# RWKV and block-attention hybrid layer with gated merge and residual output

A Trainium2 kernel in Tile, and a series of changes to it. Each change is traced through the code, then its result is given.

The kernel normalises 256 tokens of width 2048, projects them through `w_in`, runs an RWKV branch and a softmax attention branch, gates and merges both, and adds the output projection to `x`. Weights stream through `raw` tiles; each half is split into `hi` and `lo` parts in F32R, and PE adds three products per block in PSUM. `run_jobs(2)` prepares two jobs ahead of the matmuls, and each `run` ends in `pump()`, which advances the `urgent` generators and the first generator of `queue` by one step. Branch work lives mostly in single-slot SBUF tags that are reused again and again, with four `pm` and four `ps` slots in PSUM. Tracked tile accesses supply the semaphores, while `drain` with a mark fixes where a chunk needs earlier side work to be finished.

## The inputs

The reference program's inputs, by name, type and shape:

~~~text
x: float32 [1, 256, 2048]
norm_w: float32 [1, 2048]
w_in: float32 [1, 2048, 12416]
mu_r: float32 [1, 1024]
mu_k: float32 [1, 1024]
mu_v: float32 [1, 1024]
mu_w: float32 [1, 64]
mu_a: float32 [1, 64]
w0: float32 [1, 1024]
w_decay_up: float32 [1, 64, 1024]
a0: float32 [1, 1024]
w_iclr_up: float32 [1, 64, 1024]
k_k: float32 [1, 1024]
k_a: float32 [1, 1024]
r_k: float32 [1, 1024]
gn_w: float32 [1, 1024]
gn_b: float32 [1, 1024]
q_norm_w: float32 [1, 64]
k_norm_w: float32 [1, 64]
w_proj_rwkv: float32 [1, 1024, 2048]
w_proj_moba: float32 [1, 1024, 2048]
w_out: float32 [1, 2048, 2048]
~~~

## The kernel

This version passes the check below.

~~~python
import math
from contextlib import ExitStack
import concourse.bass as bass
import concourse.tile as tile
from concourse import mybir
from concourse.masks import make_identity
from concourse._compat import with_exitstack
F32 = mybir.dt.float32
F32R = mybir.dt.float32r
BF16 = mybir.dt.bfloat16
U8 = mybir.dt.uint8
AF = mybir.ActivationFunctionType
ALU = mybir.AluOpType
AX = mybir.AxisListType
P = 128
D = 2048
S = 256
KT = D // P
IN_COLS = 12416
GN_EPS = 64e-5
RMS_EPS = 1e-6
LAM = math.exp(-0.5)
C_R, C_K, C_V, C_ZA, C_WD = 0, 1024, 2048, 3072, 4096
C_Q, C_KQ, C_VQ, C_ZB = 4224, 5248, 6272, 7296
C_GA, C_GB = 8320, 10368
PV_NORM, PV_MUR, PV_MUK, PV_MUV, PV_W0, PV_A0 = 0, 16, 24, 32, 40, 48
PV_KK, PV_KA, PV_RK, PV_GW, PV_GB = 56, 64, 72, 80, 88
PV_MUWA, PV_QN, PV_KN, PV_N = 96, 97, 98, 99
@with_exitstack
def tile_hybrid_block(ctx: ExitStack, tc: tile.TileContext, x, pv, wdu, wau,
                      w_in, w_pr, w_pm, w_out, out):
    nc = tc.nc
    act, dve, pool, pe, sp = nc.scalar, nc.vector, nc.gpsimd, nc.tensor, nc.sync
    cp = ctx.enter_context(tc.tile_pool(name="cp", bufs=1))
    wp = ctx.enter_context(tc.tile_pool(name="wp", bufs=2))
    sb = ctx.enter_context(tc.tile_pool(name="sb", bufs=1))
    dp = ctx.enter_context(tc.tile_pool(name="dp", bufs=1, space=bass.MemoryType.DRAM))
    pm = ctx.enter_context(tc.tile_pool(name="pm", bufs=4, space=bass.MemoryType.PSUM))
    psd = ctx.enter_context(tc.tile_pool(name="psd", bufs=4, space=bass.MemoryType.PSUM))
    cnt = [0]
    def nm(s):
        cnt[0] += 1
        return f"{s}_{cnt[0]}"
    def T(tag, shape, dt=F32, bufs=1):
        return sb.tile(shape, dt, tag=tag, name=nm(tag), bufs=bufs)
    def PSM():
        return pm.tile([P, 512], F32, tag="pm", name=nm("pm"))
    def PSS():
        return psd.tile([P, 512], F32, tag="ps", name=nm("ps"))
    def C(name, shape, dt=F32):
        return cp.tile(shape, dt, tag=name, name=name)
    def f32(ap):
        return ap.bitcast(F32)
    xs = [[T(t, [P, 1024]) for t in row] for row in (("k", "cs"), ("a", "kk"))]
    def load_x(c0, c1):
        for t in range(2):
            sp.dma_start(xs[t][c0 // 1024][:, c0 % 1024:(c1 - 1) % 1024 + 1],
                         x[t * P:(t + 1) * P, c0:c1])
    load_x(0, 512)
    epsr = C("epsr", [P, 1])
    pool.memset(epsr, RMS_EPS)
    ident = C("ident", [P, P])
    make_identity(nc, ident)
    PV = C("pv", [P, PV_N])
    pool.dma_start(PV, pv)
    warm = C("warm", [P, 1])
    act.activation(warm, epsr, AF.Sqrt)
    epsg = C("epsg", [P, 1])
    pool.memset(epsg, GN_EPS)
    m2 = C("m2", [P, 2, 64], U8)
    mq = C("mq", [P, 2, P], U8)
    mtmp = T("LL1", [P, 3, P])
    mone = T("sg", [P, P])
    pool.memset(mone, 1.0)
    for i, (step, op) in enumerate(((1, ALU.is_gt), (1, ALU.is_ge), (-1, ALU.is_ge))):
        pool.affine_select(mtmp[:, i, :], mone, pattern=[[step, P]], compare_op=op, fill=0.0, base=0,
                           channel_multiplier=-step)
    for i in range(2):
        for p in range(2):
            sl = slice(64 * p, 64 * p + 64)
            dve.tensor_copy(m2[sl, i, :], mtmp[sl, i, sl])
    dve.tensor_copy(mq[:, 1, :], mtmp[:, 2, :])
    dve.tensor_copy(mq[:, 0, :], mone)
    bones = C("bones", [P, P], F32R)
    pool.memset(mone, 0.0)
    pool.memset(mone[0:64, 0:64], 1.0)
    pool.memset(mone[64:128, 64:128], 1.0)
    dve.tensor_copy(bones, mone)
    sel2 = C("sel2", [P, 2])
    pool.memset(sel2, 0.0)
    pool.memset(sel2[0:64, 0:1], 1.0)
    pool.memset(sel2[64:128, 1:2], 1.0)
    rst = C("rst", [P, 16, 65], BF16)
    pool.memset(rst, 1.0)
    pool.memset(rst[:, :, 0:1], 0.0)
    omu = C("omu", [P, 25])
    dve.tensor_scalar(omu[:, 0:24], PV[:, PV_MUR:PV_MUR + 24], -1.0, 1.0, ALU.mult, ALU.add)
    dve.tensor_scalar(omu[:, 24:25], PV[:, PV_MUWA:PV_MUWA + 1], -1.0, 1.0, ALU.mult, ALU.add)
    LL = [T(f"LL{p}", [P, 4, 4, 2, 64]) for p in range(2)]
    X64 = T("X64", [P, 16, 64])
    for ap in (LL[0], LL[1], X64):
        pool.memset(ap, 0.0)
    xh = C("xh", [P, KT, S], F32R)
    xl = C("xl", [P, KT, S], F32R)
    ssx = C("ssx", [P, 2, 2])
    rsx = C("rsx", [P, 2])
    rbc = C("rbc", [P, S])
    turned = {}
    def turn_x(*js):
        for j in js:
            turned[j] = pt = PSS()
            for t in range(2):
                for i in range(2):
                    k = 2 * j + i
                    pe.transpose(pt[:, i * S + t * P:i * S + (t + 1) * P],
                                 xs[t][k // 8][:, (k % 8) * P:(k % 8 + 1) * P], ident)
    def scale_hi(j, i):
        k = 2 * j + i
        act.activation(xh[:, k, :], turned[j][:, i * S:(i + 1) * S], AF.Identity,
                       scale=PV[:, PV_NORM + k:PV_NORM + k + 1])
    def scale_lo(j, i):
        k = 2 * j + i
        dve.scalar_tensor_tensor(xl[:, k, :], turned[j][:, i * S:(i + 1) * S],
                                 PV[:, PV_NORM + k:PV_NORM + k + 1], f32(xh[:, k, :]),
                                 ALU.mult, ALU.subtract)
    sqd = T("ep", [P, 1024])
    def square_x(t, hf):
        act.activation(sqd, xs[t][hf], AF.Square, accum_out=ssx[:, t, hf:hf + 1])
    def rms_x():
        dve.tensor_reduce(rsx, ssx, AX.X, ALU.add)
        act.activation(rsx, rsx, AF.Sqrt, bias=epsr, scale=1.0 / D)
        dve.reciprocal(rsx, rsx)
        pt = PSS()
        for t in range(2):
            pe.transpose(pt[:, t * P:(t + 1) * P], rsx[:, t:t + 1].to_broadcast([P, P]), ident)
        dve.tensor_copy(rbc, pt[:, 0:S])
    rbc2 = rbc.rearrange("p (o t) -> p o t", o=1).to_broadcast([P, 2, S])
    def normed(o, ps):
        dve.tensor_tensor(o.rearrange("p (f t) -> p f t", f=2), ps.rearrange("p (f t) -> p f t", f=2),
                          rbc2, ALU.mult)
    queue = []
    urgent = []
    done = set()
    def add_side(gen, mark=None):
        queue.append((gen, mark))
    def step(q):
        while q:
            gen, mark = q[0]
            try:
                next(gen)
                return
            except StopIteration:
                q.pop(0)
                if mark:
                    done.add(mark)
    def step_urgent():
        for gen in list(urgent):
            try:
                next(gen)
            except StopIteration:
                urgent.remove(gen)
    def pump():
        step_urgent()
        step(queue)
    def drain(mark=None):
        while (queue or urgent) and (mark is None or mark not in done):
            step_urgent()
            step(queue)
    jobs = []
    def split_hi(job, i=None):
        if not i:
            job["hi"] = wp.tile([P, 1024], F32R, tag="hi", name=nm("hi"), bufs=3)
            job["src"] = job["raw"][:, job["hf"] * 1024:(job["hf"] + 1) * 1024]
        c = slice(0, 1024) if i is None else slice(512 * i, 512 * i + 512)
        act.activation(job["hi"][:, c], job["src"][:, c], AF.Copy)
    def split_lo(job, i=None):
        if not i:
            job["lo"] = wp.tile([P, 1024], F32R, tag="lo", name=nm("lo"), bufs=3)
        c = slice(0, 1024) if i is None else slice(512 * i, 512 * i + 512)
        dve.tensor_tensor(job["lo"][:, c], job["src"][:, c], f32(job["hi"][:, c]), ALU.subtract)
    loads = []
    def emit_load(j):
        wsrc, r0, nk, c0, w = loads[j]["spec"]
        raw = wp.tile([P, 2048], F32, tag="raw", name=nm("raw"), bufs=2)
        loads[j]["raw"] = raw
        rv = raw.rearrange("p (k c) -> p k c", k=nk)
        cuts = (0, 1, 2, 4) if j == 0 else (0, 2, 4) if j < 3 else (0, nk)
        for ka, kb in zip(cuts, cuts[1:]):
            if j == 2 and ka:
                load_x(1536, 2048)
            sp.dma_start(rv[:, ka:kb, :],
                         wsrc[r0 + ka * P:r0 + kb * P, c0:c0 + w].rearrange("(k p) c -> p k c", p=P))
        if j < 2:
            load_x(*((512, 1024), (1024, 1536))[j])
    def chunk(wsrc, c0, w, kts, mm, post, pre=None, acc=None):
        nk = 2048 // w
        st = {}
        for b in range(kts // nk):
            ld = dict(spec=(wsrc, b * nk * P, nk, c0, w))
            loads.append(ld)
            for hf in range(2):
                jobs.append(dict(ld=len(loads) - 1, hf=hf, st=st, mm=mm, k0=b * nk + hf * nk // 2,
                                 nk=nk // 2, w=w, last=kts - 1, first=(b == 0 and hf == 0),
                                 end=(b == kts // nk - 1 and hf == 1), post=post, pre=pre))
    ordered = {mybir.EngineType.DVE, mybir.EngineType.Activation, mybir.EngineType.PE}
    def run_jobs(look):
        n = len(jobs)
        emitted = [0]
        def ensure(j):
            while emitted[0] <= j and emitted[0] < len(loads):
                emit_load(emitted[0])
                emitted[0] += 1
        def prep(i):
            jb = jobs[i]
            ensure(jb["ld"] + 1)
            jb["raw"] = loads[jb["ld"]]["raw"]
            if i >= KT // 2:
                split_hi(jb)
                split_lo(jb)
            elif i:
                split_hi(jb)
                scale_hi(i, 0)
                scale_hi(i, 1)
                split_lo(jb)
                scale_lo(i, 0)
                scale_lo(i, 1)
            else:
                for u in range(2):
                    split_hi(jb, u)
                    scale_hi(0, u)
                    split_lo(jb, u)
                    scale_lo(0, u)
        def run(i):
            jb = jobs[i]
            if jb["first"] and jb["pre"]:
                jb["pre"]()
            jb["mm"](jb)
            if jb["end"]:
                jb["post"](jb["st"])
            pump()
        wt = PSS()
        with tc.manual_schedule(engines=ordered):
            for _ in range(8):
                pe.transpose(wt[:, 0:P], ident, ident)
            for j, i, turns, sqs in ((None, 0, (0, 1), ()), (None, 1, (), ()), (0, 2, (2, 3), ()),
                                     (1, 3, (), ((0, 0), (1, 0))), (2, 4, (4, 5), ((0, 1), (1, 1))),
                                     (3, 5, (6, 7), ())):
                if j is not None:
                    run(j)
                turn_x(*turns)
                prep(i)
                for a in sqs:
                    square_x(*a)
        for i in range(6, n + look):
            if i < n:
                prep(i)
            if i == 6:
                rms_x()
            if i >= look:
                run(i - look)
    def mm_fm(mh, ml):
        def f(jb):
            st, w, nk = jb["st"], jb["w"], jb["nk"]
            nf = w // P
            if jb["first"]:
                st["ps"] = [PSM() for _ in range((nf + 1) // 2)]
            hi = jb["hi"].rearrange("p (k c) -> p k c", k=nk)
            lo = jb["lo"].rearrange("p (k c) -> p k c", k=nk)
            order = [(i, fi, (ps,)) for i, ps in ((0, 0), (0, 2), (0, 1), (1, 0), (1, 2), (1, 1)) for fi in range(nf)] if (
                jb is jobs[0]) else [(i, fi, (0, 1, 2)) for i in range(nk) for fi in range(nf)]
            for i, fi, passes in order:
                k = jb["k0"] + i
                o = st["ps"][fi // 2][:, (fi % 2) * S:(fi % 2 + 1) * S]
                cs = slice(fi * P, (fi + 1) * P)
                for ps in passes:
                    pe.matmul(o, (hi, hi, lo)[ps][:, i, cs], (mh, ml, mh)[ps](k),
                              start=(k == 0 and fi % 2 == 0 and ps == 0),
                              stop=(k == jb["last"] and ps == 2), skip_group_check=True)
        return f
    def mm_tm(sh, sl, cuts=((0, 0, 512), (1, 0, 512)), done=None):
        def f(jb):
            st, w, nk = jb["st"], jb["w"], jb["nk"]
            if jb["first"]:
                st["ps"] = [PSS() if i > 1 else PSM() for i in range(len(cuts))]
            hi = jb["hi"].rearrange("p (k c) -> p k c", k=nk)
            lo = jb["lo"].rearrange("p (k c) -> p k c", k=nk)
            order = [(i, q) for i in range(nk) for q in range(len(cuts))]
            for i, q in sorted(order, key=lambda e: e[1]) if jb is jobs[-1] else order:
                t, ca, cb = cuts[q]
                k = jb["k0"] + i
                o = st["ps"][q][:, 0:cb - ca]
                ts, cs, end = slice(t * P, (t + 1) * P), slice(ca, cb), k == jb["last"]
                pe.matmul(o, sh[:, k, ts], hi[:, i, cs], start=(k == 0), stop=False)
                pe.matmul(o, sh[:, k, ts], lo[:, i, cs], start=False, stop=False)
                pe.matmul(o, sl[:, k, ts], hi[:, i, cs], start=False, stop=end)
                if end and done:
                    done(o, t, ca, cb)
        return f
    fm_x = mm_fm(lambda k: xh[:, k, :], lambda k: xl[:, k, :])
    tm_x = mm_tm(xh, xl)
    R = [dict(), dict()]
    wa = C("wa", [P, S])
    xx = C("xx", [P, 4, S], F32R)
    def shift_post(key, tag, g, mu0, o0):
        def post(st):
            o = T(tag, [P, 4, S])
            for fi in range(4):
                if fi % 2 == 0:
                    tp = T("qsq", [P, 512])
                    normed(tp, st["ps"][fi // 2])
                ps = tp[:, (fi % 2) * S:(fi % 2 + 1) * S]
                col = 4 * g + fi
                act.activation(o[:, fi, :], ps, AF.Identity, scale=omu[:, o0 + col:o0 + col + 1])
                dve.scalar_tensor_tensor(o[:, fi, 1:S], ps[:, 0:S - 1],
                                         PV[:, mu0 + col:mu0 + col + 1], o[:, fi, 1:S],
                                         ALU.mult, ALU.add)
            R[g][key] = o
        return post
    def wa_post(st):
        ps = T("qsq", [P, S])
        dve.tensor_tensor(ps, st["ps"][0][:, 0:S], rbc, ALU.mult)
        act.activation(wa, ps, AF.Identity, scale=omu[:, 24:25])
        dve.scalar_tensor_tensor(wa[:, 1:S], ps[:, 0:S - 1], PV[:, PV_MUWA:PV_MUWA + 1],
                                 wa[:, 1:S], ALU.mult, ALU.add)
        act.activation(wa[0:64], wa[0:64], AF.Tanh)
        for i in range(2):
            src = wa[64 * i:64 * i + 64]
            for sl in (slice(0, 64), slice(64, 128)):
                act.activation(xx[sl, 2 * i, :], src, AF.Copy)
            for sl in (slice(0, 64), slice(64, 128)):
                dve.tensor_tensor(xx[sl, 2 * i + 1, :], src, f32(xx[64 * i:64 * i + 64, 2 * i, :]),
                                  ALU.subtract)
    def rsqrt_bc(n, eps_ap, scale):
        act.activation(n, n, AF.Sqrt, bias=eps_ap, scale=scale)
        dve.reciprocal(n, n)
    def head_sums(ps, parts, half):
        for i in range(2):
            fs = slice((2 * half + i) * S, (2 * half + i + 1) * S)
            for u in range(2):
                pe.matmul(ps[:, i * S:(i + 1) * S], bones, parts[u][:, fs], start=(u == 0),
                          stop=(u == 1))
    def rwkv_elem(g):
        r = R[g]
        lr = T("ep", [P, 2, 512])
        for i, src in enumerate((wdu, wau)):
            for sl in (slice(0, 64), slice(64, 128)):
                act.dma_start(lr[sl, i, :], src[:, g * 512:(g + 1) * 512])
        yield
        yield
        th = T("bk", [P, 2, 512], F32R)
        lw = T("lora", [P, 2, 512], F32R)
        act.activation(th[64:128], lr[64:128], AF.Copy)
        act.activation(lw[0:64], lr[0:64], AF.Copy)
        dve.tensor_tensor(lw[64:128], lr[64:128], f32(th[64:128]), ALU.subtract)
        yield
        sg = T("sg", [P, 4, 4, 65])
        a = T("a", [P, 4, S])
        pool.memset(sg[:, :, :, 0:1], 0.0)
        for half in range(2):
            pw, pa = PSS(), PSS()
            for i in range(2):
                fi = 2 * half + i
                col = 4 * g + fi
                fs = slice(fi * P, (fi + 1) * P)
                for j, ps in enumerate((pw, pa)):
                    o = ps[:, i * S:(i + 1) * S]
                    pe.matmul(o, lw[:, j, fs], xx[:, 2 * j, :], start=True, stop=False)
                    pe.matmul(o, lw[:, j, fs], xx[:, 2 * j + 1, :], start=False, stop=True)
                act.activation(sg[:, fi, :, 1:65],
                               pw[:, i * S:(i + 1) * S].rearrange("p (c t) -> p c t", c=4),
                               AF.Sigmoid, bias=PV[:, PV_W0 + col:PV_W0 + col + 1])
                act.activation(a[:, fi, :], pa[:, i * S:(i + 1) * S], AF.Sigmoid,
                               bias=PV[:, PV_A0 + col:PV_A0 + col + 1])
            yield
        cs = T("cs", [P, 16, 65])
        dve.tensor_tensor_scan(cs.rearrange("p a b -> p (a b)"), rst.rearrange("p a b -> p (a b)"),
                               sg.rearrange("p f c t -> p (f c t)"), 0.0, ALU.mult, ALU.add)
        yield
        cc = T("sg", [P, 16, 65])
        dve.tensor_tensor(cc, cs, cs[:, :, 32:33].to_broadcast([P, 16, 65]), ALU.subtract)
        yield
        ep = T("ep", [P, 4, 4, 65])
        em = T("cs", [P, 4, 4, 65])
        act.activation(ep.rearrange("p f c t -> p (f c) t"), cc, AF.Exp, scale=-LAM)
        act.activation(em.rearrange("p f c t -> p (f c) t"), cc, AF.Exp, scale=LAM)
        fac = T("fac", [P, 4, 3])
        dve.tensor_tensor(fac, ep[:, :, 0:3, 64], em[:, :, 1:4, 0], ALU.mult)
        r["fac"] = fac
        yield
        k = r["k"]
        kk = T("kk", [P, 4, S])
        sn = T("bk", [P, 2, 1024])
        sq = sn[:, 0, :].rearrange("p (f t) -> p f t", f=4)
        for fi in range(4):
            col = 4 * g + fi
            dve.tensor_scalar(kk[:, fi, :], k[:, fi, :], PV[:, PV_KK + col:PV_KK + col + 1], None,
                              ALU.mult)
        act.activation(sq, kk, AF.Square)
        yield
        pn = PSS()
        pn4 = pn[:, 0:16].rearrange("p (c f e) -> p c f e", c=2, f=4)
        for c in range(2):
            for fi in range(4):
                pe.matmul(pn4[:, c, fi, :], sq[:, fi, c * P:(c + 1) * P], sel2, start=True, stop=True)
        n = T("n", [P, 16])
        act.activation(n, pn[:, 0:16], AF.Sqrt)
        dve.tensor_scalar(n, n, 1e-12, None, ALU.max)
        dve.reciprocal(n, n)
        nx = sn[:, 1, :].rearrange("p (a b) -> p a b", b=64)
        dve.tensor_copy(nx, n.rearrange("p (a o) -> p a o", o=1).to_broadcast([P, 16, 64]))
        yield
        yield
        for half in range(2):
            pb = PSS()
            for i in range(2):
                fi = 2 * half + i
                for c in range(2):
                    pe.transpose(pb[:, i * S + c * P:i * S + (c + 1) * P],
                                 nx[:, c * 8 + 2 * fi:c * 8 + 2 * fi + 2, :].rearrange(
                                     "p a b -> p (a b)"), ident)
            v = kk[:, 2 * half:2 * half + 2, :].rearrange("p f t -> p (f t)")
            dve.tensor_tensor(v, v, pb, ALU.mult)
        yield
        ar = T("ar", [P, 4, 4, 2, 64])
        r["ar"], r["ep"] = ar, ep
        kk4 = kk.rearrange("p f (c t) -> p f c t", c=4)
        dve.tensor_tensor(ar[:, :, :, 0, :], kk4, ep[:, :, :, 0:64], ALU.mult)
        t1 = sq
        for fi in range(4):
            col = 4 * g + fi
            dve.tensor_scalar(t1[:, fi, :], a[:, fi, :], -1.0, PV[:, PV_KA + col:PV_KA + col + 1],
                              ALU.add, ALU.mult)
        yield
        dve.scalar_tensor_tensor(k, t1, 1.0, k, ALU.add, ALU.mult)
        yield
        dve.scalar_tensor_tensor(a, kk, -1.0, a, ALU.mult, ALU.mult)
        yield
        bk = T("bk", [P, 4, 4, 2, 64])
        r["bk"] = bk
        a4 = a.rearrange("p f (c t) -> p f c t", c=4)
        k4 = k.rearrange("p f (c t) -> p f c t", c=4)
        for p in range(2):
            sl = slice(64 * p, 64 * p + 64)
            dve.tensor_tensor(bk[sl, :, :, p, :], a4[sl], em[sl, :, :, 1:65], ALU.mult)
            pool.tensor_tensor(bk[sl, :, :, 1 - p, :], k4[sl], em[sl, :, :, 1:65], ALU.mult)
            yield
    def rwkv_r(g):
        r = R[g]
        rr, k, ep, ar, bk = r["r"], r["k"], r["ep"], r["ar"], r["bk"]
        dve.tensor_tensor(ar[:, :, :, 1, :], rr.rearrange("p f (c t) -> p f c t", c=4),
                          ep[:, :, :, 1:65], ALU.mult)
        yield
        for fi in range(4):
            col = 4 * g + fi
            dve.scalar_tensor_tensor(rr[:, fi, :], rr[:, fi, :], PV[:, PV_RK + col:PV_RK + col + 1],
                                     k[:, fi, :], ALU.mult, ALU.mult)
        yield
        rv = rr.rearrange("p f t -> p (f t)")
        rh, rl = T("a", [P, 1024], F32R), T("cs", [P, 1024], F32R)
        act.activation(rh, rv, AF.Copy)
        dve.tensor_tensor(rl, rv, f32(rh), ALU.subtract)
        r["rr"] = (rh, rl)
        yield
        for fi in range(4):
            pss = [PSS() for _ in range(2)]
            for c in range(4):
                for p in range(2):
                    sl = slice(64 * p, 64 * p + 64)
                    pe.matmul(pss[p][:, c * P:(c + 1) * P],
                              bk[sl, fi, c].rearrange("p a t -> p (a t)"),
                              ar[sl, fi, c].rearrange("p a t -> p (a t)"), start=True, stop=True)
            for p in range(2):
                dve.copy_predicated(
                    LL[p][:, fi].rearrange("p c a t -> p c (a t)"),
                    m2.rearrange("p a t -> p (a t)").rearrange("p (o t) -> p o t", o=1)
                    .to_broadcast([P, 4, P]),
                    pss[p].rearrange("p (c t) -> p c t", c=4))
            yield
        G = T("sg", [64, 32, 32])
        gd = dp.tile([4, 4, 4, 32, 32], F32, tag="gd", name=nm("gd"))
        for b in range(4):
            h = b % 2
            for fi in range(4):
                act.dma_start(gd[b, fi].rearrange("c s t -> s c t"),
                              LL[b // 2][32 * b:32 * b + 32, fi, :, 0, 32 * h:32 * h + 32])
        act.dma_start(G, gd.rearrange("b f c s t -> (b f c) s t"))
        Ti = T("kk", [64, 32, 32])
        pool.memset(Ti, 0.0)
        pool.memset(Ti.rearrange("p a b -> p (a b)")[:, 0:1024:33], 1.0)
        r["G"], r["Ti"] = G, Ti
    def inverse(g):
        r = R[g]
        G, Ti = r["G"], r["Ti"]
        for j in range(31):
            nt = 31 - j
            tmp = T("tmp", [64, 256], bufs=2)
            tv = tmp[:, 0:nt * (j + 1)].rearrange("p (t s) -> p t s", t=nt)
            gcol = G[:, j, j + 1:32].rearrange("p (t o) -> p t o", o=1)
            trow = Ti[:, j:j + 1, 0:j + 1]
            dve.tensor_tensor(tv, gcol.to_broadcast([64, nt, j + 1]),
                              trow.to_broadcast([64, nt, j + 1]), ALU.mult)
            dst = Ti[:, j + 1:32, 0:j + 1]
            dve.tensor_tensor(dst, dst, tv, ALU.add)
            if j % 2:
                yield
        td = dp.tile([4, 16, 32, 32], F32, tag="td", name=nm("td"))
        act.dma_start(td.rearrange("b h t s -> (b h) t s"), Ti)
        DB = T("cs", [P, 2, 16, 32])
        Dn = DB[:, 0]
        r["DB"] = DB
        for b in range(4):
            act.dma_start(Dn[32 * b:32 * b + 32], td[b].rearrange("h t s -> t h s"))
        for _ in range(5):
            yield
    def merge(g):
        r = R[g]
        Dn, BT = r["DB"][:, 0], r["DB"][:, 1]
        for b in range(4):
            dve.transpose(X64[32 * b:32 * b + 32, :, 32 * (b % 2):32 * (b % 2) + 32],
                          Dn[32 * b:32 * b + 32])
        yield
        part = [(i, slice(64 * i, 64 * i + 32), slice(64 * i + 32, 64 * i + 64)) for i in range(2)]
        pbt = [PSS() for _ in range(2)]
        for hc in range(16):
            for i, lo, hi in part:
                pe.matmul(pbt[i][hi, hc * 32:hc * 32 + 32], LL[i][lo, hc // 4, hc % 4, 0, 32:64],
                          Dn[lo, hc, :], start=True, stop=True)
        for i, lo, hi in part:
            act.activation(BT[hi].rearrange("p a b -> p (a b)"), pbt[i][hi, :], AF.Copy)
        yield
        px = [PSS() for _ in range(2)]
        for hc in range(16):
            for i, lo, hi in part:
                pe.matmul(px[i][lo, hc * 32:hc * 32 + 32], BT[hi, hc, :], X64[hi, hc, 32:64],
                          start=True, stop=True)
        for i, lo, hi in part:
            act.activation(X64[lo, :, 32:64], px[i][lo, :].rearrange("p (a b) -> p a b", b=32),
                           AF.Copy)
        yield
    yaT = C("yaT", [P, 8, S])
    def rwkv_tr(g):
        r = R[g]
        v, bk, rr = r["v"], r["bk"], r["r"]
        UV = T("UV", [P, 4, 2, 4, 64])
        BK = T("BK", [P, 3, 512])
        r["UV"], r["BK"] = UV, BK
        pool.memset(UV[0:64, :, 0], 0.0)
        pool.memset(UV[64:128, :, 1], 0.0)
        for cp_ in range(2):
            ps = PSS()
            for fi in range(4):
                pe.transpose(ps[:, fi * P:(fi + 1) * P], v[:, fi, cp_ * P:(cp_ + 1) * P], ident)
            p4 = ps.rearrange("q (f p e) -> q f p e", f=4, p=2)
            for cc in range(2):
                sl = slice(64 * cc, 64 * cc + 64)
                for p in range(2):
                    so = slice(64 - 64 * p, 128 - 64 * p)
                    act.activation(UV[so, 2 * cp_ + cc, p], p4[sl, :, p, :], AF.Copy)
            yield
        for half in range(2):
            ps = PSS()
            fs = slice(2 * half, 2 * half + 2)
            head_sums(ps, r["rr"], half)
            ya = yaT[:, 4 * g + 2 * half:4 * g + 2 * half + 2, :]
            dve.tensor_tensor(ya.rearrange("p f t -> p (f t)"),
                              v[:, fs, :].rearrange("p f t -> p (f t)"), ps, ALU.mult)
            for i in range(2):
                col = 4 * g + 2 * half + i
                dve.tensor_scalar(ya[:, i, :], ya[:, i, :], PV[:, PV_GB + col:PV_GB + col + 1], None,
                                  ALU.add)
            yield
        for c in range(3):
            ps = PSS()
            for fi in range(4):
                pe.transpose(ps[:, fi * P:(fi + 1) * P],
                             bk[:, fi, c].rearrange("p a t -> p (a t)"), ident)
            act.activation(BK[:, c, :], ps, AF.Copy)
            yield
    def zipped(a, b):
        live = [a, b]
        while live:
            for x in list(live):
                try:
                    next(x)
                except StopIteration:
                    live.remove(x)
            if live:
                yield
    def rwkv_mid(g):
        yield
        yield from zipped(inverse(g), rwkv_tr(g))
        yield from merge(g)
    def chunk_sums(ps, c0, c, which, UV, ar, St):
        for fi in range(4):
            for p in range(2):
                pe.matmul(ps[64 * p:64 * p + 64, c0 + 64 * fi:c0 + 64 * fi + 64],
                          LL[p][:, fi, c, which, :], UV[:, c, p, fi, :], start=(fi == 0),
                          stop=(c == 0), skip_group_check=True)
        if c:
            for fi in range(4):
                for p in range(2):
                    sl = slice(64 * p, 64 * p + 64)
                    pe.matmul(ps[sl, c0 + 64 * fi:c0 + 64 * fi + 64], ar[sl, fi, c, which, :],
                              St[sl, fi, :], start=False, stop=True, skip_group_check=True)
    def rwkv_v(g):
        r = R[g]
        ar, UV, BK, fac = r["ar"], r["UV"], r["BK"], r["fac"]
        heads = [(p, fi, slice(64 * p, 64 * p + 64), slice(64 * fi, 64 * fi + 64))
                 for fi in range(4) for p in range(2)]
        St = None
        for c in range(4):
            ps = PSS()
            Zs = T("Zs", [P, 256])
            chunk_sums(ps, 0, c, 0, UV, ar, St)
            act.activation(Zs, ps[:, 0:256], AF.Copy)
            yield
            ps = PSS()
            for p, fi, sl, cols in heads:
                pe.matmul(ps[sl, cols], X64[sl, fi * 4 + c, :], Zs[sl, cols], start=True, stop=True)
            for p in range(2):
                sl = slice(64 * p, 64 * p + 64)
                act.activation(UV[sl, c, p], ps[sl, 0:256].rearrange("q (f e) -> q f e", f=4),
                               AF.Copy)
            yield
            nSt = None
            if c < 3:
                ps = PSS()
                for p, fi, sl, cols in heads:
                    pe.matmul(ps[sl, cols], BK[:, c, fi * P + 64 * p:fi * P + 64 * p + 64],
                              UV[:, c, p, fi, :], start=True, stop=True)
                nSt = T("St", [P, 4, 64], bufs=2)
                ps4 = ps[:, 0:256].rearrange("p (f v) -> p f v", f=4)
                if c:
                    dve.tensor_tensor(nSt, St, ps4, ALU.add)
                    ps4 = nSt
                dve.tensor_tensor(nSt, ps4, fac[:, :, c:c + 1].to_broadcast([P, 4, 64]), ALU.mult)
            if c % 2 == 0:
                py = PSS()
            chunk_sums(py, (c % 2) * 256, c, 1, UV, ar, St)
            St = nSt
            if c % 2:
                urgent.append(group_norm(g, c // 2, py))
            yield
    def group_norm(g, cp_, py):
        py8 = py.rearrange("p (h e) -> p h e", h=8)
        st = T("st", [P, 2, 8])
        def bc(ap, n=P, h=8):
            return ap.rearrange("p (h o) -> p h o", o=1).to_broadcast([n, h, 64])
        dve.tensor_reduce(st[:, 0, :], py8, AX.X, ALU.add)
        dve.tensor_scalar(st[:, 0, :], st[:, 0, :], 1.0 / 64, None, ALU.mult)
        YY = T("a", [P, 2, 8, 64])
        Y, y2 = YY[:, 0], YY[:, 1]
        dve.tensor_tensor(Y, py8, bc(st[:, 0, :]), ALU.subtract)
        act.activation(y2, Y, AF.Square)
        yield
        dve.tensor_reduce(st[:, 1, :], y2, AX.X, ALU.add)
        rsqrt_bc(st[:, 1, :], epsg, 1.0 / 64)
        yield
        Yt = y2.rearrange("p (f q) e -> p f q e", f=4)
        for p in range(2):
            for cc in range(2):
                sl, so = slice(64 * p, 64 * p + 64), slice(64 * cc, 64 * cc + 64)
                dve.tensor_tensor(Yt[so, :, p, :], Y[sl, 4 * cc:4 * cc + 4, :],
                                  bc(st[sl, 1, 4 * cc:4 * cc + 4], 64, 4), ALU.mult)
        yield
        yield
        ps = PSS()
        Yf = y2.rearrange("p h e -> p (h e)")
        for fi in range(4):
            pe.transpose(ps[:, fi * P:(fi + 1) * P], Yf[:, fi * P:(fi + 1) * P], ident)
        for fi in range(4):
            ya = yaT[:, 4 * g + fi, cp_ * P:(cp_ + 1) * P]
            dve.scalar_tensor_tensor(ya, ps[:, fi * P:(fi + 1) * P],
                                     PV[:, PV_GW + 4 * g + fi:PV_GW + 4 * g + fi + 1], ya,
                                     ALU.mult, ALU.add)
        yield
    M = [dict(), dict()]
    oT = C("oT", [P, 8, S])
    def qk_post(key, g):
        tag = ("qn", "kn")["qk".index(key)]
        def trans(qn):
            qT = T(tag, [P, 4, S])
            M[g][key] = qT
            w = PV[:, PV_QN:PV_QN + 1] if key == "q" else PV[:, PV_KN:PV_KN + 1]
            yield
            yield
            yield
            for half in range(2):
                ps = PSS()
                for i in range(2):
                    fi = 2 * half + i
                    for t in range(2):
                        pe.transpose(ps[:, i * S + t * P:i * S + (t + 1) * P],
                                     qn[:, t, fi * P:(fi + 1) * P], ident)
                act.activation(qT[:, 2 * half:2 * half + 2, :].rearrange("p f t -> p (f t)"), ps,
                               AF.Identity, scale=w)
            yield
        def post(st):
            qn = T("qkn", [P, 2, 512])
            ss = T("ss" + key, [P, 2, 8])
            for t in range(2):
                sq = T("qsq", [P, 512])
                act.activation(sq, st["ps"][t], AF.Square, scale=rsx[:, t:t + 1])
                dve.tensor_reduce(ss[:, t, :], sq.rearrange("p (h e) -> p h e", h=8), AX.X, ALU.add)
            ssf = ss.rearrange("p t h -> p (t h)")
            rsqrt_bc(ssf, epsr, 1.0 / 64)
            for t in range(2):
                dve.tensor_scalar(ss[:, t, :], ss[:, t, :], rsx[:, t:t + 1], None, ALU.mult)
            for t in range(2):
                dve.tensor_tensor(qn[:, t, :].rearrange("p (h e) -> p h e", h=8),
                                  st["ps"][t].rearrange("p (h e) -> p h e", h=8),
                                  ss[:, t, :].rearrange("p (h o) -> p h o", o=1).to_broadcast(
                                      [P, 8, 64]), ALU.mult)
            urgent.append(trans(qn))
        return post
    def vq_post(g):
        def post(st):
            vq = T("vq", [P, 2, 512])
            for t in range(2):
                act.activation(vq[:, t, :], st["ps"][t], AF.Identity, scale=rsx[:, t:t + 1])
            M[g]["v"] = vq
        return post
    def moba(g):
        q, k, v = M[g]["q"], M[g]["k"], M[g]["v"]
        smt = [T(t, [P, 2, 512]) for t in ("sg", "cs")]
        for ap in smt:
            pool.memset(ap, -1e30)
        yield
        prs = T("bk", [P, 2, 2, 512])
        pts = T("ar", [P, 2, 2, 4, P])
        us = [dict(u=u, nh=2 if u else 4, nk=S if u else P) for u in range(3)]
        halves = [slice(0, 64), slice(64, 128)]
        po = []
        def logits(w):
            u, nh, nk = w["u"], w["nh"], w["nk"]
            pss = [PSS() for _ in range(2)]
            for i in range(nh):
                fi = i if u == 0 else 2 * (u - 1) + i
                for p, rows in enumerate(halves):
                    pe.matmul(pss[p][:, i * nk:(i + 1) * nk],
                              q[rows, fi, 0:P] if u == 0 else q[rows, fi, P:S],
                              k[rows, fi, 0:nk], start=True, stop=True)
            if u == 0:
                mask = mq[:, 1:2, :].to_broadcast([P, 4, P])
            else:
                mask = mq.rearrange("p a t -> p (a t)").rearrange(
                    "p (o t) -> p o t", o=1).to_broadcast([P, 2, S])
            w["Pr"], w["sum"] = [], []
            for p in range(2):
                sm = smt[u > 0][:, p, :].rearrange("p (a b) -> p a b", a=nh)
                dve.copy_predicated(sm, mask, pss[p].rearrange("p (f t) -> p f t", f=nh))
                mx = T("mx", [P, 4], bufs=2)
                dve.tensor_reduce(mx[:, 0:nh], sm, AX.X, ALU.max)
                dve.tensor_scalar(mx[:, 0:nh], mx[:, 0:nh], -0.125, None, ALU.mult)
                Pr = prs[:, u % 2, p, :].rearrange("p (a b) -> p a b", a=nh)
                sums = T("smx", [P, 4], bufs=4)
                for i in range(nh):
                    act.activation(Pr[:, i, :], sm[:, i, :], AF.Exp, scale=0.125,
                                   bias=mx[:, i:i + 1], accum_out=sums[:, i:i + 1])
                w["Pr"].append(Pr)
                w["sum"].append(sums)
        def normal(w, p):
            nh, nk, sums, Pr = w["nh"], w["nk"], w["sum"][p], w["Pr"][p]
            dve.reciprocal(sums[:, 0:nh], sums[:, 0:nh])
            dve.tensor_tensor(Pr, Pr, sums[:, 0:nh].rearrange(
                "p (h o) -> p h o", o=1).to_broadcast([P, nh, nk]), ALU.mult)
        def turn(w, p):
            ps = PSS()
            for i in range(4):
                pe.transpose(ps[:, i * P:(i + 1) * P],
                             prs[:, w["u"] % 2, p, i * P:(i + 1) * P], ident)
            act.activation(pts[:, w["u"] % 2, p].rearrange("p a t -> p (a t)"), ps, AF.Copy)
        def pv(w):
            u = w["u"]
            pt = pts[:, u % 2]
            if u < 2:
                po.append(PSS())
            o = po[-1]
            for i in range(4 if u == 0 else 2):
                fi = i if u == 0 else 2 * (u - 1) + i
                for b in range(1 if u == 0 else 2):
                    for p, rows in enumerate(halves):
                        col = slice(fi * P + 64 * p, fi * P + 64 * p + 64)
                        pe.matmul(o[rows, fi * P:(fi + 1) * P], v[:, b, col],
                                  pt[:, p, i if u == 0 else 2 * i + b, :],
                                  start=(b == 0), stop=(b == (u > 0)), skip_group_check=True)
            if u != 1:
                t = slice(0, P) if u == 0 else slice(P, S)
                act.activation(oT[:, 4 * g:4 * g + 4, t], o.rearrange("p (f t) -> p f t", f=4),
                               AF.Copy)
        logits(us[0])
        yield
        for n in range(3):
            normal(us[n], 0)
            normal(us[n], 1)
            if n < 2:
                logits(us[n + 1])
            yield
            turn(us[n], 0)
            yield
            turn(us[n], 1)
            yield
            pv(us[n])
            yield
    gates = {}
    gslots = []
    def gate_post(key, i):
        def post(st):
            if not gates:
                for tag, n in (("LL0", 4), ("LL1", 4), ("X64", 2), ("UV", 4), ("a", 2)):
                    gt = T(tag, [P, n, 512])
                    gslots.extend(gt[:, u, :] for u in range(n))
            for j in range(2):
                gt = gslots.pop(0)
                normed(gt, st["ps"][j])
                act.activation(gt, gt, AF.Sigmoid)
                gates[key, 2 * i + j] = gt
        return post
    ysp = {}
    zsil = {}
    def z_post(key, i, tag):
        def post(st):
            zs = T(tag, [P, 2, 512])
            zsil[key, i] = zs
            for j in range(2):
                sg = T("qsq", [P, 512])
                normed(zs[:, j, :], st["ps"][j])
                act.activation(sg, zs[:, j, :], AF.Sigmoid)
                dve.tensor_tensor(zs[:, j, :], zs[:, j, :], sg, ALU.mult)
        return post
    def y_split(key, src):
        for i in range(2):
            tags = ((("qn", "kn"), ("vq", "v")), (("bk",), ("BK", "ep")))["ba".index(key)][i]
            if len(tags) == 1:
                yy = T(tags[0], [P, 2, 4, S], F32R)
                yh, yl = yy[:, 0], yy[:, 1]
            else:
                yh, yl = T(tags[0], [P, 4, S], F32R), T(tags[1], [P, 4, S], F32R)
            ysp.setdefault((key, "h"), []).append(yh)
            ysp.setdefault((key, "l"), []).append(yl)
            y = src[:, 4 * i:4 * i + 4, :].rearrange("p f t -> p (f t)")
            zs = zsil[key, i].rearrange("p a t -> p (a t)")
            hv, lv = yh.rearrange("p f t -> p (f t)"), yl.rearrange("p f t -> p (f t)")
            dve.tensor_tensor(y, y, zs, ALU.mult)
            act.activation(hv, y, AF.Copy)
            yield
            dve.tensor_tensor(lv, y, f32(hv), ALU.subtract)
            yield
    def fm_y(key):
        return mm_fm(lambda k: ysp[key, "h"][k // 4][:, k % 4, :],
                     lambda k: ysp[key, "l"][k // 4][:, k % 4, :])
    mrg = {}
    def pb_post(i):
        def post(st):
            mt = T(("ar", "sg")[i % 2], [P, 2, 512])
            for j in range(2):
                m1 = mt[:, j, :]
                dve.tensor_tensor(m1, gates["b", 2 * i + j], st["ps"][j], ALU.mult)
                mrg[i, j] = m1
        return post
    mh_t, ml_t = [], []
    def pa_post(i):
        def post(st):
            if not mh_t:
                mh_t.append(cp.tile([P, KT, S], F32R, tag="xh", name="mgh"))
                ml_t.append(cp.tile([P, KT, S], F32R, tag="xl", name="mgl"))
            mt = T(("cs", "kk")[i % 2], [P, 2, 512])
            for j in range(2):
                m = mt[:, j, :]
                dve.tensor_tensor(m, gates["a", 2 * i + j], st["ps"][j], ALU.mult)
                dve.tensor_tensor(m, m, mrg[i, j], ALU.add)
                f0 = 4 * i + 2 * j
                hv = mh_t[0][:, f0:f0 + 2, :].rearrange("p f t -> p (f t)")
                lv = ml_t[0][:, f0:f0 + 2, :].rearrange("p f t -> p (f t)")
                act.activation(hv, m, AF.Copy)
                dve.tensor_tensor(lv, m, f32(hv), ALU.subtract)
        return post
    def out_pre(i, st_x):
        def pre():
            xt = T(("k", "r")[i % 2], [P, 2, 512])
            for t in range(2):
                xr = xt[:, t, :]
                act.dma_start(xr, x[t * P:(t + 1) * P, i * 512:(i + 1) * 512])
                st_x[t] = xr
        return pre
    def out_done(i, st_x):
        def done(ps, t, ca, cb):
            o = st_x[t][:, ca:cb]
            dve.tensor_tensor(o, o, ps, ALU.add)
            (act if t and not ca else sp).dma_start(
                out[t * P:(t + 1) * P, i * 512 + ca:i * 512 + cb], o)
        return done
    def out_mm(cuts, done):
        return lambda jb: mm_tm(mh_t[0], ml_t[0], cuts, done)(jb)
    def then(post, *gens):
        def f(st):
            post(st)
            for gen, mark in gens:
                add_side(gen, mark)
        return f
    def need(mark):
        return lambda: drain(mark)
    def with_need(mark, post):
        def f(st):
            drain(mark)
            post(st)
        return f
    for g in range(2):
        c = 512 * g
        chunk(w_in, C_K + c, 512, KT, fm_x, shift_post("k", "k", g, PV_MUK, 8))
        post = shift_post("r", "r", g, PV_MUR, 0)
        if g == 0:
            chunk(w_in, C_WD, 128, KT, fm_x, then(wa_post, (rwkv_elem(0), "e0")))
        else:
            post = then(post, (rwkv_elem(1), "e1"))
        chunk(w_in, C_R + c, 512, KT, fm_x, then(post, (rwkv_r(g), f"r{g}")))
        vp = then(shift_post("v", "v", g, PV_MUV, 16), (rwkv_mid(g), f"i{g}"), (rwkv_v(g), f"v{g}"))
        chunk(w_in, C_V + c, 512, KT, fm_x, with_need("v0", vp) if g else vp)
        qp = qk_post("q", g)
        chunk(w_in, C_Q + c, 512, KT, tm_x, with_need("m0", qp) if g else qp)
        chunk(w_in, C_KQ + c, 512, KT, tm_x, qk_post("k", g))
        chunk(w_in, C_VQ + c, 512, KT, tm_x, then(vq_post(g), (moba(g), f"m{g}")))
    for i in range(2):
        chunk(w_in, C_ZB + 512 * i, 512, KT, fm_x, z_post("b", i, ("k", "r")[i]))
    for i in range(2):
        post = z_post("a", i, ("qkn", "lora")[i])
        if i == 1:
            post = then(post, (y_split("b", oT), None), (y_split("a", yaT), "y"))
        chunk(w_in, C_ZA + 512 * i, 512, KT, fm_x, post)
    for ki, key in enumerate("ab"):
        for i in range(4):
            chunk(w_in, (C_GA if key == "a" else C_GB) + 512 * i, 512, KT, fm_x,
                  with_need("v1", gate_post(key, i)))
    for i in range(4):
        chunk(w_pm, 512 * i, 512, 8, fm_y("b"), pb_post(i), pre=need("y"))
        chunk(w_pr, 512 * i, 512, 8, fm_y("a"), pa_post(i))
    for i in range(4):
        sx = {}
        cuts = ((0, 0, 512), (1, 0, 256), (1, 256, 512)) if i == 3 else ((0, 0, 512), (1, 0, 512))
        chunk(w_out, 512 * i, 512, KT, out_mm(cuts, out_done(i, sx)), lambda st: None,
              pre=out_pre(i, sx))
    run_jobs(2)
    drain()
_W = ["w_in", "w_proj_rwkv", "w_proj_moba", "w_out"]
def kernel(**inputs):
    import numpy as np
    import concourse.bacc as bacc
    from concourse.bass_utils import run_bass_kernel_spmd
    a = {k: np.ascontiguousarray(v) for k, v in inputs.items()}
    def cols(name):
        return a[name].reshape(-1, P).T
    pv = np.concatenate(
        [cols(n) for n in ("norm_w", "mu_r", "mu_k", "mu_v", "w0", "a0", "k_k", "k_a", "r_k",
                            "gn_w", "gn_b")]
        + [np.concatenate([a["mu_w"].reshape(-1), a["mu_a"].reshape(-1)]).reshape(P, 1)]
        + [np.concatenate([a[n].reshape(-1)] * 2).reshape(P, 1) for n in ("q_norm_w", "k_norm_w")],
        axis=1)
    feeds = {
        "x": a["x"].reshape(S, D),
        "pv": np.ascontiguousarray(pv),
        "w_decay_up": a["w_decay_up"].reshape(64, 1024),
        "w_iclr_up": a["w_iclr_up"].reshape(64, 1024),
        "w_in": a["w_in"].reshape(D, IN_COLS),
        "w_proj_rwkv": a["w_proj_rwkv"].reshape(1024, D),
        "w_proj_moba": a["w_proj_moba"].reshape(1024, D),
        "w_out": a["w_out"].reshape(D, D),
    }
    nc = bacc.Bacc("TRN2", target_bir_lowering=False, num_devices=1)
    arrays, args = {}, []
    for name, v in feeds.items():
        arrays[f"in_{name}_dram"] = v
        args.append(nc.dram_tensor(f"in_{name}_dram", v.shape, mybir.dt.from_np(v.dtype),
                                   kind="ExternalInput").ap())
    args.append(nc.dram_tensor("out_0_dram", (S, D), F32, kind="ExternalOutput").ap())
    with tile.TileContext(nc, schedule_with_timeline_sim=True) as tc:
        tile_hybrid_block(tc, *args)
    r = run_bass_kernel_spmd(nc, [arrays], core_ids=[0])
    return r.results[0]["out_0_dram"].reshape(1, S, D)
~~~

## The check

Each version is built for the chip and then run in the instruction-level simulator with its race detector on. The run must end, and the outputs must be finite and agree with the reference within bounds. A version can fail by a data race (a PSUM bank conflict among them), a semaphore race, a deadlock, NaN or inf, wrong values, a read of memory that it has not written, or a refusal by the build. The simulator fills memory that was never written with NaN and refuses most reads of bytes that still belong to an earlier tile. Tile gives a tile its slot at its first write; tiles of one tag take their slots in the order in which the code first writes them, while other ready work may be reordered; a deadlock over slots is found when the kernel is built.

## Change 1, to the kernel above

~~~diff
--- before.py
+++ after.py
@@ -397,29 +397,20 @@
                               ALU.mult)
         act.activation(sq, kk, AF.Square)
         yield
-        pn = PSS()
-        pn4 = pn[:, 0:16].rearrange("p (c f e) -> p c f e", c=2, f=4)
-        for c in range(2):
-            for fi in range(4):
-                pe.matmul(pn4[:, c, fi, :], sq[:, fi, c * P:(c + 1) * P], sel2, start=True, stop=True)
-        n = T("n", [P, 16])
-        act.activation(n, pn[:, 0:16], AF.Sqrt)
-        dve.tensor_scalar(n, n, 1e-12, None, ALU.max)
-        dve.reciprocal(n, n)
-        nx = sn[:, 1, :].rearrange("p (a b) -> p a b", b=64)
-        dve.tensor_copy(nx, n.rearrange("p (a o) -> p a o", o=1).to_broadcast([P, 16, 64]))
-        yield
+        sqv = sq.rearrange("p f t -> p (f t)")
+        sqh, sql = (T(t, [P, 1024], F32R) for t in ("sg", "ar"))
+        act.activation(sqh, sqv, AF.Copy)
+        dve.tensor_tensor(sql, sqv, f32(sqh), ALU.subtract)
         yield
         for half in range(2):
-            pb = PSS()
-            for i in range(2):
-                fi = 2 * half + i
-                for c in range(2):
-                    pe.transpose(pb[:, i * S + c * P:i * S + (c + 1) * P],
-                                 nx[:, c * 8 + 2 * fi:c * 8 + 2 * fi + 2, :].rearrange(
-                                     "p a b -> p (a b)"), ident)
+            pn = PSS()
+            head_sums(pn, (sqh, sql), half)
+            n = sn[:, 1, 512 * half:512 * half + 512]
+            act.activation(n, pn, AF.Sqrt)
+            dve.tensor_scalar(n, n, 1e-12, None, ALU.max)
             v = kk[:, 2 * half:2 * half + 2, :].rearrange("p f t -> p (f t)")
-            dve.tensor_tensor(v, v, pb, ALU.mult)
+            dve.reciprocal(n, n)
+            dve.tensor_tensor(v, v, n, ALU.mult)
         yield
         ar = T("ar", [P, 4, 4, 2, 64])
         r["ar"], r["ep"] = ar, ep
~~~

This change replaces the token-major norm with its PE transposes in `rwkv_elem` by a split of `sq` into `sqh` and `sql`, summed per head with `head_sums`. Two things are to be checked: whether the `sg` and `ar` slots are free of earlier readers when `sqh` and `sql` are written, and whether `head_sums` puts each head's sum on the rows and columns of `kk` that it scales.

The tile ahead of `sqh` under tag `sg` is `cc`, read by the two `AF.Exp` activations that fill `ep` and `em`, both written above the split. Tag `ar` has no earlier tile when `g` is 0. When `g` is 1 its last tile is `pts` of `moba(0)`; `step(queue)` advances only `q[0]`, so every read of `pts` is written before `e1` begins. Each slot is released by earlier instructions, and the later `ar` and `G` are written after `head_sums` has read `sql` and `sqh`.

`bones` holds ones in rows and columns 0 to 63 and in 64 to 127, so each output row receives the sum over its head's 64 rows. `fs` takes the 256 columns of block `2 * half + i` and lands them at `i * S`; `v` lists the same two blocks in the same order. The group for `i` = 0 ends before `i` = 1 sets `start`, which clears status bits and not data, as the Trainium skill's page "PSUM — Partial Sum Buffer" states. `n` matches `v` row by row and column by column.

Verdict: it passes the check.

Result: the version passed the check.

## Change 2, on top of change 1

~~~diff
--- before.py
+++ after.py
@@ -86,10 +86,6 @@
     pool.memset(mone[0:64, 0:64], 1.0)
     pool.memset(mone[64:128, 64:128], 1.0)
     dve.tensor_copy(bones, mone)
-    sel2 = C("sel2", [P, 2])
-    pool.memset(sel2, 0.0)
-    pool.memset(sel2[0:64, 0:1], 1.0)
-    pool.memset(sel2[64:128, 1:2], 1.0)
     rst = C("rst", [P, 16, 65], BF16)
     pool.memset(rst, 1.0)
     pool.memset(rst[:, :, 0:1], 0.0)
@@ -510,21 +506,22 @@
             dve.transpose(X64[32 * b:32 * b + 32, :, 32 * (b % 2):32 * (b % 2) + 32],
                           Dn[32 * b:32 * b + 32])
         yield
-        part = [(i, slice(64 * i, 64 * i + 32), slice(64 * i + 32, 64 * i + 64)) for i in range(2)]
         pbt = [PSS() for _ in range(2)]
-        for hc in range(16):
-            for i, lo, hi in part:
-                pe.matmul(pbt[i][hi, hc * 32:hc * 32 + 32], LL[i][lo, hc // 4, hc % 4, 0, 32:64],
-                          Dn[lo, hc, :], start=True, stop=True)
-        for i, lo, hi in part:
+        for i in range(2):
+            lo, hi = slice(64 * i, 64 * i + 32), slice(64 * i + 32, 64 * i + 64)
+            for fi in range(4):
+                for c in range(4):
+                    hc = fi * 4 + c
+                    pe.matmul(pbt[i][hi, hc * 32:hc * 32 + 32], LL[i][lo, fi, c, 0, 32:64],
+                              Dn[lo, hc, :], start=True, stop=True)
             act.activation(BT[hi].rearrange("p a b -> p (a b)"), pbt[i][hi, :], AF.Copy)
         yield
         px = [PSS() for _ in range(2)]
-        for hc in range(16):
-            for i, lo, hi in part:
+        for i in range(2):
+            lo, hi = slice(64 * i, 64 * i + 32), slice(64 * i + 32, 64 * i + 64)
+            for hc in range(16):
                 pe.matmul(px[i][lo, hc * 32:hc * 32 + 32], BT[hi, hc, :], X64[hi, hc, 32:64],
                           start=True, stop=True)
-        for i, lo, hi in part:
             act.activation(X64[lo, :, 32:64], px[i][lo, :].rearrange("p (a b) -> p a b", b=32),
                            AF.Copy)
         yield
@@ -790,6 +787,8 @@
             turn(us[n], 0)
             yield
             turn(us[n], 1)
+            if n == 0:
+                logits(us[2])
             yield
             pv(us[n])
             yield
~~~

This change drops `sel2`, regroups the matmuls of `merge` by half, and adds a call of `logits(us[2])` after the second `turn` when `n` is 0. Two things are to be checked: whether the added call leaves the `prs` and `smx` values of `us[1]` intact until `normal` and `turn` read them, and whether each `px[i]` copy into `X64` spares rows that later matmuls read.

`prs` is indexed by `u % 2`, so `us[1]` holds half 1 while `us[0]` and `us[2]` share half 0. The added call writes half 0 after both `turn(us[0], ...)` calls have read it, and half 1 is untouched. `smt[1]` is shared, but the `AF.Exp` reads of `us[1]` are written before. Of four `smx` slots `us[0]` and `us[1]` take two each; the added call takes the two that `normal(us[0], ...)` has finished with. At `n` = 1, `normal(us[1], ...)` reads its sums, and the next `logits(us[2])` then resets `w["Pr"]` and `w["sum"]` and rewrites half 0, so `us[2]` is normalised once.

For `i` = 0 the `px` matmuls read `BT` and `X64` at rows 32 to 63, and the copy writes rows 0 to 31. For `i` = 1 they read rows 96 to 127, and the copy writes rows 64 to 95. The first copy misses every row that the second group reads. `hc = fi * 4 + c` selects the same `LL` block as `hc // 4, hc % 4`, and `sel2` has no reader left.

Verdict: it passes the check.

Result: the version passed the check.

## Change 3, on top of change 2

~~~diff
--- before.py
+++ after.py
@@ -532,8 +532,6 @@
         UV = T("UV", [P, 4, 2, 4, 64])
         BK = T("BK", [P, 3, 512])
         r["UV"], r["BK"] = UV, BK
-        pool.memset(UV[0:64, :, 0], 0.0)
-        pool.memset(UV[64:128, :, 1], 0.0)
         for cp_ in range(2):
             ps = PSS()
             for fi in range(4):
@@ -542,7 +540,7 @@
             for cc in range(2):
                 sl = slice(64 * cc, 64 * cc + 64)
                 for p in range(2):
-                    so = slice(64 - 64 * p, 128 - 64 * p)
+                    so = slice(64 * p, 64 * p + 64)
                     act.activation(UV[so, 2 * cp_ + cc, p], p4[sl, :, p, :], AF.Copy)
             yield
         for half in range(2):
@@ -787,8 +785,6 @@
             turn(us[n], 0)
             yield
             turn(us[n], 1)
-            if n == 0:
-                logits(us[2])
             yield
             pv(us[n])
             yield
~~~

This change removes the two memsets of `UV`, writes the transposed `v` into the rows `64 * p` onward, and drops the added `logits(us[2])` call. Two things are to be checked: whether every row of `UV[:, c, p]` is written before `chunk_sums` reads it, and whether the later `UV[sl, c, p]` copy in `rwkv_v` leaves the `v` rows in place.

Eight activations now write `UV` in `rwkv_tr`, one for each chunk `2 * cp_ + cc` and each `p`, and `so` sends them to rows `64 * p` onward. That covers rows 0 to 63 of `UV[:, c, 0]` and rows 64 to 127 of `UV[:, c, 1]`; the other half of each block has no write before `rwkv_v`. There, at `c` = 0, `chunk_sums(ps, 0, c, 0, UV, ar, St)` takes `UV[:, c, p, fi, :]` over all 128 partitions. Its first matmul, `fi` = 0 and `p` = 0, reads rows 64 to 127 that nothing has filled. On a chip it would multiply whatever bytes lie there, so the harm is real.

The copy into `UV[sl, c, p]` in `rwkv_v` has `sl` starting at `64 * p`, the same rows as `so`, so it overwrites the transposed `v`. That second fault is met later, because the copy needs `Zs`, which comes from that first `chunk_sums`. Removing the extra `logits(us[2])` leaves one call for each entry of `us`. The read of the unwritten `UV` rows decides.

Verdict: it reads memory that it has not written, or goes out of bounds.

Result: the version read memory that it had not written, or went out of bounds.

~~~text
RuntimeError: Attempt to read data for sbuf tensor UV_173_1395 (id: 163) accessed memory that's partially uninitialized
~~~

## Change 4, to the kernel above

~~~diff
--- before.py
+++ after.py
@@ -251,13 +251,15 @@
                 prep(i)
                 for a in sqs:
                     square_x(*a)
-        for i in range(6, n + look):
-            if i < n:
-                prep(i)
-            if i == 6:
-                rms_x()
-            if i >= look:
-                run(i - look)
+        with tc.manual_schedule(engines={mybir.EngineType.PE}):
+            for i in range(6, n + look):
+                if i < n:
+                    prep(i)
+                if i == 6:
+                    rms_x()
+                if i >= look:
+                    run(i - look)
+            drain()
     def mm_fm(mh, ml):
         def f(jb):
             st, w, nk = jb["st"], jb["w"], jb["nk"]
@@ -519,21 +521,22 @@
             dve.transpose(X64[32 * b:32 * b + 32, :, 32 * (b % 2):32 * (b % 2) + 32],
                           Dn[32 * b:32 * b + 32])
         yield
-        part = [(i, slice(64 * i, 64 * i + 32), slice(64 * i + 32, 64 * i + 64)) for i in range(2)]
         pbt = [PSS() for _ in range(2)]
-        for hc in range(16):
-            for i, lo, hi in part:
-                pe.matmul(pbt[i][hi, hc * 32:hc * 32 + 32], LL[i][lo, hc // 4, hc % 4, 0, 32:64],
-                          Dn[lo, hc, :], start=True, stop=True)
-        for i, lo, hi in part:
+        for i in range(2):
+            lo, hi = slice(64 * i, 64 * i + 32), slice(64 * i + 32, 64 * i + 64)
+            for fi in range(4):
+                for c in range(4):
+                    hc = fi * 4 + c
+                    pe.matmul(pbt[i][hi, hc * 32:hc * 32 + 32], LL[i][lo, fi, c, 0, 32:64],
+                              Dn[lo, hc, :], start=True, stop=True)
             act.activation(BT[hi].rearrange("p a b -> p (a b)"), pbt[i][hi, :], AF.Copy)
         yield
         px = [PSS() for _ in range(2)]
-        for hc in range(16):
-            for i, lo, hi in part:
+        for i in range(2):
+            lo, hi = slice(64 * i, 64 * i + 32), slice(64 * i + 32, 64 * i + 64)
+            for hc in range(16):
                 pe.matmul(px[i][lo, hc * 32:hc * 32 + 32], BT[hi, hc, :], X64[hi, hc, 32:64],
                           start=True, stop=True)
-        for i, lo, hi in part:
             act.activation(X64[lo, :, 32:64], px[i][lo, :].rearrange("p (a b) -> p a b", b=32),
                            AF.Copy)
         yield
@@ -799,6 +802,8 @@
             turn(us[n], 0)
             yield
             turn(us[n], 1)
+            if n == 0:
+                logits(us[2])
             yield
             pv(us[n])
             yield
@@ -940,7 +945,6 @@
         chunk(w_out, 512 * i, 512, KT, out_mm(cuts, out_done(i, sx)), lambda st: None,
               pre=out_pre(i, sx))
     run_jobs(2)
-    drain()
 _W = ["w_in", "w_proj_rwkv", "w_proj_moba", "w_out"]
 def kernel(**inputs):
     import numpy as np
~~~

This change puts the main job loop and `drain()` under a manual schedule of PE, regroups the matmuls of `merge`, and adds a `logits(us[2])` call. Two things are to be checked: whether no PE instruction, in written order, waits for a `ps` or `pm` slot that only a later PE instruction can free, and whether the repeated `logits(us[2])` spares `prs` and `smx` data still to be read.

`(nf + 1) // 2` gives a chunk of width 512 two `pm` tiles, and `mm_tm` takes two as well, out of four slots. `run` writes the ACT and DVE reads of those tiles before the next chunk's first matmul, and no generator takes `pm`. At the loop's start `turned[6]` and `turned[7]` hold two of four `ps` slots until `prep(6)` and `prep(7)` read them on ACT and DVE; `rms_x` takes a third. Generators hold at most two tiles at once, such as `pw` and `pa` or `pbt`, and read them in the same step. Only `py` and the second `po` tile outlive a step, with single tiles passing beside them. The third cut of the last chunk takes one `ps` tile when no generator is left. Four slots cover each case without any later PE instruction.

The added `logits(us[2])` writes `prs[:, 0]` after both `turn(us[0], ...)` calls have read it; `us[1]` lives in `prs[:, 1]`. Its two `smx` tiles fit in slots that `normal(us[0], ...)` is done with. The repeat comes after `normal(us[1], ...)` and refills `prs[:, 0]` before `normal(us[2], ...)`, so no pending value is lost.

Verdict: it passes the check.

Result: the version passed the check.

## Change 5, on top of change 4

~~~diff
--- before.py
+++ after.py
@@ -251,15 +251,13 @@
                 prep(i)
                 for a in sqs:
                     square_x(*a)
-        with tc.manual_schedule(engines={mybir.EngineType.PE}):
-            for i in range(6, n + look):
-                if i < n:
-                    prep(i)
-                if i == 6:
-                    rms_x()
-                if i >= look:
-                    run(i - look)
-            drain()
+        for i in range(6, n + look):
+            if i < n:
+                prep(i)
+            if i == 6:
+                rms_x()
+            if i >= look:
+                run(i - look)
     def mm_fm(mh, ml):
         def f(jb):
             st, w, nk = jb["st"], jb["w"], jb["nk"]
@@ -802,8 +800,6 @@
             turn(us[n], 0)
             yield
             turn(us[n], 1)
-            if n == 0:
-                logits(us[2])
             yield
             pv(us[n])
             yield
@@ -945,6 +941,7 @@
         chunk(w_out, 512 * i, 512, KT, out_mm(cuts, out_done(i, sx)), lambda st: None,
               pre=out_pre(i, sx))
     run_jobs(2)
+    drain()
 _W = ["w_in", "w_proj_rwkv", "w_proj_moba", "w_out"]
 def kernel(**inputs):
     import numpy as np
~~~

This change takes the main job loop out of the manual schedule, moves `drain()` back after `run_jobs(2)`, and removes the added `logits(us[2])` call. Two things are to be checked: whether `logits` still runs once for each entry of `us` before `normal` reads its sums, and whether the half-by-half order in `merge` keeps every `BT` and `X64` read behind its write without the fixed PE order.

`logits(us[0])` stands before the loop, and `if n < 2:` calls `logits(us[n + 1])` for `n` = 0 and 1, so three calls fill three entries. `normal(us[n], ...)` reads a `w["sum"]` that was filled before its trip began. Of four `smx` slots `us[0]` and `us[1]` take two each, and `us[2]` takes the pair that `normal(us[0], ...)` has read. `drain()` still follows the last job, so the generators are traced in the same sequence.

In `merge`, the copy out of `pbt[i]` writes `BT[hi]`, and the `px[i]` matmuls read those rows; the dependency recorded on the tile becomes a semaphore wait whichever ready PE work is picked first. The `X64` rows they read, 32 to 63 and 96 to 127, come from the transposes `b` = 1 and `b` = 3, while the copies write rows 0 to 31 and 64 to 95. Each matmul has `start=True, stop=True` on its own 32 of 512 columns, so no sum depends on their order. `rwkv_v` reads `X64` behind both copies through the same tracking.

Verdict: it passes the check.

Result: the version passed the check.

## Change 6, on top of change 5

~~~diff
--- before.py
+++ after.py
@@ -421,10 +421,13 @@
             v = kk[:, 2 * half:2 * half + 2, :].rearrange("p f t -> p (f t)")
             dve.tensor_tensor(v, v, pb, ALU.mult)
         yield
-        ar = T("ar", [P, 4, 4, 2, 64])
+        ar = T("ar", [P, 4, 4, 3, 64])
         r["ar"], r["ep"] = ar, ep
         kk4 = kk.rearrange("p f (c t) -> p f c t", c=4)
-        dve.tensor_tensor(ar[:, :, :, 0, :], kk4, ep[:, :, :, 0:64], ALU.mult)
+        for p in range(2):
+            sl = slice(64 * p, 64 * p + 64)
+            (pool if p else dve).tensor_tensor(ar[sl, :, :, 2 * p, :], kk4[sl], ep[sl, :, :, 0:64],
+                                               ALU.mult)
         t1 = sq
         for fi in range(4):
             col = 4 * g + fi
~~~

This change widens `ar` to three blocks of 64 columns and writes the `kk` product to block 0 on the lower partitions and block 2 on the upper ones. Two things are to be checked: whether the `ar[sl, fi, c]` operand in `rwkv_r` is fully written and fits its `pss[p]` columns, and whether `chunk_sums` finds the block it selects by `which` written on both partition halves.

`ar[sl, fi, c]` now spans three blocks of 64, so `rearrange("p a t -> p (a t)")` gives the matmul in `rwkv_r` 192 moving columns. Its output `pss[p][:, c * P:(c + 1) * P]` stays 128 columns wide, and four such slices fill the 512 columns of the tile. A matmul yields one output column for each moving column. The first call, `fi` = 0, `c` = 0 and `p` = 0, therefore sets 192 columns against 128. The element-wise writes of `ar` before it address single blocks of 64 and agree in shape, so the trace reaches this matmul and stops there.

The operand is not fully written either: rows 0 to 63 hold blocks 0 and 1, and rows 64 to 127 hold blocks 1 and 2. In `chunk_sums`, `which` = 1 finds block 1 on all partitions, but `which` = 0 with `p` = 1 reads block 0 on rows 64 to 127, which no line writes. That second fault concerns stored values and needs a run, whereas the widths disagree while the kernel is still being traced.

Verdict: the build refuses it.

Result: the version was refused by the build.

~~~text
AssertionError: matmul output free dimension mismatch: expected 192 (rhs free dimension), but got 128
  line 240, in run: pump()
  line 164, in pump: step(queue)
  line 150, in step: next(gen)
  line 472, in rwkv_r: pe.matmul(pss[p][:, c * P:(c + 1) * P],
~~~
